# A change to a kernel

A Trainium2 kernel in raw Bass. Each change is traced through the code before it is run; then its result is given, and at the end why.

## The inputs

From the reference program:

~~~python
D_MODEL = 1024
BATCH = 1
SEQ = 512
DEPTH = 2
GRID_W = 64
CTX_LEN = 256
MIX_W = D_MODEL
DA_HEAD_DIM = 64
DA_W = MIX_W // 2
DA_HEADS = DA_W // (2 * DA_HEAD_DIM)
FN_W = MIX_W - DA_W
FN_GROUPS = 4
FN_GW = FN_W // FN_GROUPS
Q_BLOCK = 128
ROPE_THETA = 10000.0
ROPE_AXIS_DIM = DA_HEAD_DIM // 2
HY_FILTER_EMB = 33
HY_FILTER_HIDDEN = 64
HY_DECAY_TARGET = 1e-2
HY_FAST_DECAY = 0.3
HY_SLOW_DECAY = 1.5
FFN_HIDDEN = ((8 * D_MODEL // 3 + 127) // 128) * 128
N_MOD = 6
LN_EPS = 1e-5
F32 = jnp.float32
N_MIXERS = 2
N_HEADS = 8
HEAD_DIM = D_MODEL // N_HEADS
CHUNK = 64
N_GROUPS = 4
EXPERTS_PER_GROUP = 8
N_EXPERTS = N_GROUPS * EXPERTS_PER_GROUP
TOP_K = 2
D_EXPERT = D_MODEL // 2
MOE_BLOCK = 128
EPS = 1e-6
_drawn_inputs = setup_inputs
def setup_inputs(seed=0):
    out = dict(first_inputs(seed))
    for name, value in second_inputs(seed + 1).items():
        if name != "x":
            out[name + "_2"] = value
    return out
def setup_inputs(seed=0):
    import zlib
    import numpy as np
    out = dict(_drawn_inputs(seed))
    spreads = {}
    factors = {'ffn_conv_b': 3.782,
     'da_lam_q2': 2.94,
     'da_subln_g': 8.0,
     'hy_conv_b': 3.182,
     'hy_f_b1': 3.11,
     'hy_f_freq': 4.501,
     'ctx_2': 3.297,
     'c_ctx_2': 4.459,
     'onorm_a_2': 3.862}
    for name, (base, spread) in spreads.items():
        noise = np.random.default_rng([zlib.crc32(name.encode()), seed]).standard_normal(out[name].shape)
        drawn = base * np.exp(spread * noise) if base else spread * noise
        out[name] = jnp.asarray(drawn.astype(out[name].dtype))
    for name, factor in factors.items():
        out[name] = (out[name] * factor).astype(out[name].dtype)
    return out
~~~

## The kernel

This version passes the check below. Parts that the changes do not touch are left out, as marked.

~~~python
import math
from contextlib import ExitStack
import numpy as np
import concourse.bass as bass
from concourse import mybir
F32 = mybir.dt.float32
F32R = mybir.dt.float32r
I32 = mybir.dt.int32
U32 = mybir.dt.uint32
ALU = mybir.AluOpType
ACT = mybir.ActivationFunctionType
AX = mybir.AxisListType
# ... lines 13 to 15 left out
KD = D // P
T = 512
TC = 256
# ... lines 19 to 26 left out
NTC = TC // P
NTA = NT + NTC
KEYS = TC + T
# ... lines 30 to 36 left out
_VECTORS = (
    [(f"mod_b{i}", 48) for i in range(2)]
    + [(f"{n}{i}", 8) for n in ("ln1_g", "ln1_b", "ln2_g", "ln2_b") for i in range(2)]
# ... lines 40 to 56 left out
def _const_layout():
    at = 0
    for name, n in (("ident", P), ("ones", P), ("one_over_d", P), ("one_over_p", P), ("swap", P),
# ... lines 60 to 65 left out
def _constants():
# ... lines 67 to 73 left out
    put("one_over_d", 1.0 / D)
# ... lines 75 to 113 left out
    out = {"const": c, "masks": masks, "rope": rope, "fm_cs": cs, "fm_l": fl, "hy_fwd": fwd, "hy_pair": pair,
           "hy_back": back, "hy_z": z, "hy_decay": decay}
    return {k: np.ascontiguousarray(v, dtype=np.float32) for k, v in out.items()}
class Core:
    def __init__(self, nc, d, stack):
        self.nc, self.d = nc, d
        self.stack = stack
        parts = (("fixed", 0, RING0), ("ring", RING0, W0), ("work", W0, ARENA))
        with ExitStack() as names:
            self.typed = {n: names.enter_context(nc.sbuf_tensor(n + "_rounded", [P, b - a], F32R)) for n, a, b in parts}
        self.areas = [(a, b, stack.enter_context(nc.sbuf_tensor(n, [P, b - a], F32))) for n, a, b in parts]
        self.ps = stack.enter_context(nc.psum_tensor("psum", [P, 8, 512], F32))
        self.kept = {}
        self.stage_end = self.sem("stage_end")
        self.slab_in = [self.sem(f"slab_in{i}") for i in range(SLOTS)]
        self.slab_out = [self.sem(f"slab_out{i}") for i in range(SLOTS)]
        self.slabs = []
        self.arrivals = [0] * SLOTS
        self.norms = self.centred = 0
        self.x = self.view(X0, KD, T)
        self.h = self.view(H0, KD, T)
        self.hc = self.view(HC0, KD, TC)
    def shared(self, name, n):
        if name not in self.kept:
            self.kept[name] = [self.sem(name), 0]
        s, base = self.kept[name]
        self.kept[name][1] += n
        return s, base
# ... lines 142 to 160 left out
    def const(self, name):
        a, n = _CONST_COLS[name]
        return self.columns(CONST0 + a, n)
# ... lines 164 to 172 left out
    def ada(self, layer, what, m):
        a = ADA0 + 64 * layer + 8 * what + m
# ... lines 175 to 198 left out
RING0 = HC0 + KD * TC
# ... lines 200 to 207 left out
    def __init__(self, core):
        self.c = core
# ... lines 210 to 214 left out
class Load(Stage):
    def __init__(self, core):
        super().__init__(core)
        self.loaded, _ = core.shared("loaded", 64)
    def scalar(self, act):
        c, d = self.c, self.c.d
        act.dma_start(c.view(CONST0, NCONST), d["const"]).then_inc(self.loaded, 16)
# ... lines 222 to 231 left out
class ContextFetch:
    def __init__(self, core):
        self.c = core
        self.loaded, self.base = core.shared("loaded", 16)
    def fetch(self, act):
        act.dma_start(self.c.hc, self.c.d["ctx2_t"].rearrange("(k p) t -> p k t", p=P)).then_inc(self.loaded, 16)
    def wait(self, act):
        act.wait_ge(self.loaded, self.base + 16)
class Modulation(Stage):
    def __init__(self, core, layer, w, bias, cond, cond_ctx, acc=None, slabs=(0, 12)):
        super().__init__(core)
        self.layer, self.bias, self.w = layer, bias, w
        self.acc = W0 if acc is None else acc
        self.first, self.slabs = slabs[0], slabs[1] - slabs[0]
        self.jobs = [[(cond, 4 * s)] + ([(cond_ctx, 48 + 4 * s)] if cond_ctx and s < 4 else []) for s in range(*slabs)]
        self.n = []
        if acc is None:
            for s in range(self.slabs):
                self.add_slab()
        self.summed, self.base = core.shared("mod_summed", self.before(self.slabs))
        self.turned, _ = core.shared("mod_turned", self.before(self.slabs))
# ... lines 253 to 257 left out
    def vector_slab(self, dve, s):
# ... lines 259 to 269 left out
        for k in range(1, KD):
            dve.drain()
            for cond, acc in pairs:
                ins = dve.scalar_tensor_tensor(out=acc, in0=w[:, k, :], scalar=c.par(cond, k), in1=acc,
                                               op0=ALU.mult, op1=ALU.add)
                if k == KD - 1:
                    ins.then_inc(self.summed, 1)
        c.used(dve.drain(), self.n[s])
    def tensor_slab(self, pe, s):
        c = self.c
        q = self.before(s)
        for i, (_, col) in enumerate(self.jobs[s]):
            pe.wait_ge(self.summed, self.base + q + i + 1)
            for j in range(4):
                ins = pe.matmul(c.ps[:, 7, col + j:col + j + 1], c.view(self.acc + 512 * ((q + i) % 4) + 128 * j, P),
                                c.const("ones")[:, 0:1], start=True, stop=True)
            ins.then_inc(self.turned, 1)
    def finish(self, dve):
        c = self.c
        dve.wait_ge(self.turned, self.base + self.before(self.slabs))
        out = c.view(ADA0 + 64 * self.layer, 64)
# ... lines 291 to 307 left out
class Gains(Stage):
    def __init__(self, core, layer, gain, what):
        super().__init__(core)
        self.args = layer, gain, what
    def vector(self, dve):
        layer, gain, what = self.args
        v = self.c.view(ADA0 + 64 * layer + 8 * what, 8)
        dve.tensor_tensor(v, v, self.c.pars(gain), ALU.mult)
class Norm(Stage):
    def __init__(self, core, src, dst, tokens, centre, scale, shift, scratch=None, after=None):
        super().__init__(core)
        self.scratch = W0 if scratch is None else scratch
        self.src, self.dst, self.t, self.centre = src, dst, tokens, centre
        self.scale, self.shift = scale, shift
        self.after, self.next = after, None
        self.pe, self.pe0 = core.shared("norm_pe", 2 if centre else 1)
        self.dve, self.dve0 = core.shared("norm_dve", (KD if centre else 0) + 1 + KD)
        self.act, self.act0 = core.shared("norm_act", KD + 1)
        if centre:
            self.mean_done, self.dve_inv = self.pe0 + 1, self.dve0 + KD + 1
        else:
            self.mean_done, self.dve_inv = None, self.dve0 + 1
        self.var_done = self.pe0 + (2 if centre else 1)
        self.tiles, self.tiles0 = core.shared("x_tile", KD)
        self.root = core.view(self.scratch + 512 * KD, tokens)
        self.bank = 1 if centre else 0
        self.behind = 1 if centre else UNITS + 1
    def follow(self, stage, first):
        self.next, self.first = stage, first
    def wait_tile(self, eng, k):
        if self.after:
            eng.wait_ge(self.tiles, self.after.tiles0 + k + 1)
# ... lines 340 to 344 left out
    def mean_tile(self, pe, k):
        self.wait_tile(pe, k)
        ins = pe.matmul(self.c.ps[:, 0, 0:self.t], self.c.const("one_over_d"), self.src[:, k, :],
# ... lines 348 to 350 left out
    def var_tile(self, pe, k):
        pe.wait_ge(self.act, self.act0 + k + 1)
        ins = pe.matmul(self.c.ps[:, self.bank, 0:self.t], self.c.const("one_over_d"),
# ... lines 354 to 356 left out
    def tensor(self, pe):
        c = self.c
        began = self.after is not None and self.after.leads
# ... lines 360 to 387 left out
    def square(self, act, k):
        if not self.centre:
            self.wait_tile(act, k)
        src = self.dst if self.centre else self.src
        act.activation(self.c.view(self.scratch + 512 * k, self.t), src[:, k, :], ACT.Square).then_inc(self.act, 1)
    def scalar(self, act):
# ... lines 394 to 396 left out
        for k in range(KD):
            if self.centre:
                act.wait_ge(self.dve, self.dve0 + k + 1)
                self.square(act, k)
            elif self.after is None or not self.after.leads or k >= KD - UNITS - 1:
                self.square(act, k)
# ... lines 403 to 405 left out
        for k in range(KD):
# ... lines 407 to 412 left out
            ins.then_inc(self.tiles, 1)
            if self.next:
                act.wait_ge(self.tiles, self.tiles0 + k + 1)
# ... lines 416 to 424 left out
        ins = pe.matmul(out, c.rounded(w), c.rounded(x), start=(start and i == 0), stop=(stop and i == 2))
    return ins
class Parts:
    def __init__(self, core, src, src_high, count, units):
        self.c = core
        self.src = [(v[:, k, :], h[:, k, :]) for v, h in zip(src, src_high) for k in range(KD)]
        self.units = units
        self.raised, self.raised0 = core.shared("parts_raised", len(self.src))
        self.cut, self.cut0 = core.shared("parts_cut", len(self.src) + 1)
        self.made, self.made0 = core.shared("parts_high", count)
        self.low, self.low0 = core.shared("parts_low", count - 1)
# ... lines 436 to 450 left out
    def make_high(self, act, u, w, full, done):
        if full:
            act.wait_ge(full, done)
# ... lines 454 to 464 left out
    def first_two(self, pe, outs, ws):
        self.ready(pe, 0)
        self.ready(pe, 1)
        last = []
        for k in range(KD):
            self.ready_source(pe, k)
            x, x_high = self.src[k]
            last = [three(self.c, pe, outs[u], self.unit_high(u)[:, k, :], ws[u][:, k, :], x_high, x,
                          k == 0, k == KD - 1) for u in range(2)]
        return last
# ... lines 475 to 484 left out
class Project(Stage):
    def __init__(self, core, w, src, gate, keep, room):
        super().__init__(core)
        self.gate, self.keep = gate, keep
        self.norm, self.leads, self.route = None, True, None
        self.tiles, self.tiles0 = core.shared("x_tile", KD)
        self.n = [core.slab(k_slab(w, 512 * s, 512 * s + 512)) for s in range(2)]
        self.full, self.base = core.shared("tile_full", KD)
        self.parts = Parts(core, [src], [core.view(room, KD, T)], KD, unit_ring(core, room + KD * T, UNITS))
# ... lines 494 to 505 left out
    def scalar(self, act):
        c = self.c
        if self.route:
            self.route.fetch(act)
# ... lines 510 to 514 left out
        for m in range(UNITS, KD):
# ... lines 516 to 518 left out
            if not self.norm.centre and m > UNITS:
                self.norm.square(act, m - UNITS - 1)
    def vector(self, dve):
# ... lines 522 to 530 left out
        for m in range(KD):
# ... lines 532 to 534 left out
            dve.scalar_tensor_tensor(out=c.x[:, m, :], in0=c.ps[:, m, :], scalar=self.gate(m),
                                     in1=c.x[:, m, :], op0=ALU.mult, op1=ALU.add).then_inc(self.tiles, 1)
# ... lines 537 to 550 left out
class AttentionIn(Stage):
    BESIDE = [2, 5, 8, 12, 14, 17, 19, 20]
    def __init__(self, core, side):
        super().__init__(core)
        self.side = side
        w = core.d["da_w_in"][0]
        self.n = {}
        for s, kind in enumerate("qkfv"):
            at = 512 * "qkvf".index(kind)
            self.n[kind] = core.slab(k_slab(w, at, at + 512))
            for _ in range((1, 2, 2, 3)[s]):
                side.add_slab()
        self.rope_in, self.swapped, self.table = core.sem("rope_in"), core.sem("rope_swapped"), core.sem("rope_table")
        self.tiles = [("q", m) for m in range(4)] + [("k", m) for m in range(4)] + [("kc", m) for m in range(4)]
        self.tiles += [("f", m) for m in range(4)] + [("v", t) for t in range(NTA)]
        self.full, self.base = core.shared("tile_full", len(self.tiles))
        self.free, self.freed = core.shared("tile_used", len(self.tiles))
        self.h_high, self.hc_high = core.view(A_HIGH, KD, T), core.view(A_V + 512 * NTC, KD, TC)
        self.v_high = core.view(A_UNIT, KD, 512)
        self.parts = Parts(core, [core.h, core.hc], [self.h_high, self.hc_high], 16, unit_ring(core, A_UNIT, 4))
# ... lines 571 to 582 left out
    def tensor(self, pe):
        c = self.c
        def swap(r):
            pe.wait_ge(self.rope_in, r + 1)
            pe.matmul(c.ps[:, 4 + r % 2, :], c.const("swap"), c.view(A_RAW + 512 * (r % 2), T),
                      start=True, stop=True).then_inc(self.swapped, 1)
        for i, (kind, m) in enumerate(self.tiles):
# ... lines 590 to 601 left out
            else:
                u = {"q": 0, "k": 4, "kc": 4, "f": 8}[kind] + m
                x_high, x, n = (self.hc_high, c.hc, TC) if kind == "kc" else (self.h_high, c.h, T)
# ... lines 605 to 638 left out
    def vector(self, dve):
# ... lines 640 to 642 left out
        def rotate(r):
            m = r % 4
            dst = c.view(A_Q + T * m, T) if r < 4 else c.view(A_K + KEYS * m + TC, T)
# ... lines 646 to 651 left out
        for i, (kind, m) in enumerate(self.tiles):
# ... lines 653 to 659 left out
            elif kind == "kc":
                dve.tensor_copy(c.view(A_K + KEYS * m, TC), ps[:, 0:TC]).then_inc(self.free, 1)
# ... lines 662 to 672 left out
class Attention(Stage):
    TILES = HEADS * NT
    def __init__(self, core):
        super().__init__(core)
        self.lam_in = core.shared("att_lam_in", 0)[0]
        (self.lam_prod, self.lam_sum, self.lam_exp, self.scores, self.negmax, self.exp,
         self.probs, self.turned, self.copied, self.out, self.kept, self.std, self.scaled, self.opened) = (
            core.sem("att_" + n) for n in ("lam_prod", "lam_sum", "lam_exp", "scores", "negmax",
                "exp", "probs", "turned", "copied", "out", "kept", "std", "scaled", "opened"))
        self.tables = core.sem("fm_table")
        self.lam4 = core.view(A_SMALL, 4)
        self.lamp = core.view(A_SMALL + 4, 2)
        self.lame = core.view(A_SMALL + 6, 2)
        self.lamc = core.view(A_SMALL + 8, 1)
        self.mxs = core.view(A_SMALL + 40, 2, 2)
        self.nms = core.view(A_SMALL + 12, 2, 2)
        self.sms = core.view(A_SMALL + 16, 2, 2)
        self.gain = core.view(A_SMALL + 20, 1)
        self.ms = core.view(A_SMALL + 22, self.TILES)
        self.raw = core.view(A_RAW_OUT, self.TILES, P)
        self.cs = core.view(A_FM, 256)
        self.l = core.view(A_FM + 256, 2, NT, T)
# ... lines 695 to 741 left out
    def tensor(self, pe):
        c = self.c
        pe.wait_ge(self.lam_prod, 1)
        pe.matmul(c.ps[:, 7, 0:2], c.const("ones")[0:64, :], self.lamp[0:64, :], start=True, stop=True)\
# ... lines 746 to 751 left out
        for i in range(self.TILES):
# ... lines 753 to 756 left out
            for kt in range(NTA):
                if kt == 4 and i:
                    pe.wait_ge(self.kept, i)
                ins = pe.transpose(c.ps[:, 6 + kt // 4, P * (kt % 4):P * (kt % 4) + P],
                                   self.e(i, 0)[:, P * kt:P * kt + P], c.const("ident"))
# ... lines 762 to 816 left out
    def turn(self, pe):
        for h in range(HEADS):
            pe.wait_ge(self.scaled, h + 1)
            for t in range(NT):
                ins = pe.transpose(self.c.ps[:, h, P * t:P * t + P], self.raw[:, NT * h + t, :], self.c.const("ident"))
# ... lines 822 to 826 left out
class FourierMix(Stage):
    def __init__(self, core, attention):
        super().__init__(core)
        self.attention = attention
        self.full, self.free, self.done = (core.sem("fm_" + n) for n in ("full", "free", "done"))
        self.cs, self.l = attention.cs, attention.l
        self.ab = core.view(A_K, NT, 4, 256)
    def tensor(self, pe):
# ... lines 835 to 844 left out
        for g in range(4):
# ... lines 846 to 851 left out
            ins.then_inc(self.done, 1)
    def vector(self, dve):
# ... lines 854 to 859 left out
        for g in range(4):
            if g == 2:
                self.attention.finish(dve)
            dve.wait_ge(self.done, g + 1)
# ... lines 864 to 874 left out
class FfnIn(Stage):
    def __init__(self, core, i, side):
# ... lines 877 to 889 left out
        self.tiles = [(s, q) for s in range(NF // 2) for q in range(4)]
# ... lines 891 to 895 left out
    def unit(self, j):
        s, q = self.tiles[j]
# ... lines 898 to 903 left out
    def tensor(self, pe):
        c = self.c
        for j, (s, q) in enumerate(self.tiles):
# ... lines 907 to 920 left out
    def scalar(self, act):
        c, i = self.c, self.i
        def make_high(j, done):
            if j < 2 * NF:
                if j % 4 == 0:
                    c.arrived(act, self.n[j // 4])
                self.parts.make_high(act, j, self.unit(j), self.full if done else None, done)
        make_high(2, 0)
        for j, (s, q) in enumerate(self.tiles):
# ... lines 930 to 944 left out
    def vector(self, dve):
# ... lines 946 to 949 left out
        for j, (s, q) in enumerate(self.tiles):
# ... lines 951 to 967 left out
class FfnOut(Stage):
    def __init__(self, core, i, gate):
        super().__init__(core)
        self.gate, self.leads, self.ahead = gate, False, None
        self.tiles, self.tiles0 = core.shared("x_tile", KD)
        w = core.d["ffn_w_out"][i]
        self.n = [core.slab(row_slab(w, 512 * s, min(512 * s + 512, FFN))) for s in range(6)]
        self.full, self.base = core.shared("tile_full", KD)
        self.cut, self.cut0 = core.shared("parts_cut", NF)
        self.low, self.low0 = core.shared("parts_low", NF)
        self.made, self.made0 = core.shared("parts_high", NF)
        self.free, self.free0 = core.shared("parts_free", NF - 1)
        self.raised, self.raised0 = core.shared("parts_raised", NF)
# ... lines 981 to 1003 left out
    def scalar(self, act):
        c = self.c
        for kt in range(NF):
# ... lines 1007 to 1012 left out
            if kt == 8 and self.ahead:
                self.ahead.fetch(act)
    def vector(self, dve):
# ... lines 1016 to 1023 left out
        for m in range(KD):
            dve.wait_ge(self.full, self.base + m + 1)
            dve.scalar_tensor_tensor(out=c.x[:, m, :], in0=c.ps[:, m, :], scalar=self.gate(m),
                                     in1=c.x[:, m, :], op0=ALU.mult, op1=ALU.add).then_inc(self.tiles, 1)
# ... lines 1028 to 1038 left out
class HyenaFilter(Stage):
    def __init__(self, core):
        super().__init__(core)
        (self.inputs, self.tables, self.lin, self.reduced, self.sine, self.raw, self.windowed,
         self.absolute, self.summed, self.sumdiff, self.spec, self.spec_out) = (
            core.sem("hyf_" + n) for n in ("inputs", "tables", "lin", "reduced", "sine", "raw", "windowed",
                "absolute", "summed", "sumdiff", "spec", "spec_out"))
# ... lines 1046 to 1058 left out
        self.abs, self.total = core.view(HC0, 2, D), core.view(Y_BUF, D)
        core.hy_norm = core.view(ADA0 + 256 - 16, KD)
        self.k = core.view(Y_K, 2, NT, D)
    def fetch(self, act):
        d, s = self.c.d, self.inputs
        act.dma_start(self.z[0:33, :], d["hy_z"]).then_inc(s, 16)
        w4 = d["hy_f_w4"][0].rearrange("p (a b n) -> p a b n", a=2, b=2)
        for b in range(2):
            cols, rows = slice(HID * b, HID * b + HID), slice(HID * b, HID * b + HID)
            act.dma_start(self.w1[0:33, cols], d["hy_f_w1"][0]).then_inc(s, 16)
            act.dma_start(self.w23[0:HID, 0, cols], d["hy_f_w2"][0]).then_inc(s, 16)
            act.dma_start(self.w23[0:HID, 1, cols], d["hy_f_w3"][0]).then_inc(s, 16)
            act.dma_start(self.w4[rows], w4[:, :, b, :]).then_inc(s, 16)
            for i, n in enumerate(("hy_f_b1", "hy_f_b2", "hy_f_b3", "hy_f_freq")):
                act.dma_start(self.vec[rows, i:i + 1], d[n].rearrange("a (p b) -> (a p) b", b=1)).then_inc(s, 16)
    def scalar(self, act):
# ... lines 1075 to 1077 left out
        for layer in range(3):
            act.wait_ge(self.reduced, layer + 1)
            act.activation(self.hid, self.arg, ACT.Sin).then_inc(self.sine, 1)
        for i in range(2 * NT):
# ... lines 1082 to 1084 left out
            if i >= 2:
                act.wait_ge(self.summed, i - 1)
            act.activation(self.abs[:, i % 2, :], src, ACT.Abs).then_inc(self.absolute, 1)
    def vector(self, dve):
# ... lines 1089 to 1092 left out
        for layer in range(3):
            dve.wait_ge(self.lin, layer + 1)
            dve.tensor_scalar(arg, c.ps[:, 0, :], self.vec[:, layer:layer + 1], freq, ALU.add, ALU.mult)
# ... lines 1096 to 1122 left out
        for j in range(8):
# ... lines 1124 to 1134 left out
            if j == 0:
                dve.tensor_copy(self.total, self.abs[:, 0, :]).then_inc(self.summed, 1)
            else:
                dve.tensor_tensor(self.total, self.total, self.abs[:, j % 2, :], ALU.add).then_inc(self.summed, 1)
# ... lines 1139 to 1141 left out
    def tensor(self, pe):
# ... lines 1143 to 1145 left out
        for layer in range(2):
            pe.wait_ge(self.sine, layer + 1)
            pe.matmul(c.ps[:, 0, :], self.w23[0:HID, layer, :], self.hid[0:HID, :], start=True, stop=True)\
# ... lines 1149 to 1172 left out
        pe.wait_ge(self.summed, 2 * NT)
        for m in range(KD):
            ins = pe.matmul(c.ps[:, 7, m:m + 1], self.total[:, P * m:P * m + P], c.const("ones")[:, 0:1],
# ... lines 1176 to 1179 left out
    def __init__(self, core, side):
        super().__init__(core)
        self.side = side
        w = core.d["hy_w_in"][0]
        self.order = [m for part in (1, 2, 0) for m in range(8 * part, 8 * part + 8)]
        self.n = []
        side.add_slab()
        for s in range(6):
            self.n.append(core.slab(k_slab(w, P * self.order[4 * s], P * self.order[4 * s] + 512)))
            side.add_slab()
            if s < 5:
                side.add_slab()
        self.full, self.full0 = core.shared("tile_full", 24)
        self.centre, self.centre0 = core.shared("tile_centre", 24)
        self.conv, self.conv0 = core.shared("tile_used", 24)
        self.parts = Parts(core, [core.h], [core.view(Y_TAB, KD, T)], 24, unit_ring(core, HC0, 2))
# ... lines 1196 to 1256 left out
class HyenaConv(Stage):
    def __init__(self, core):
        super().__init__(core)
        (self.table, self.turned, self.turned_out, self.spec, self.prod, self.y, self.y_out) = (
            core.sem("hyc_" + n) for n in ("table", "turned", "turned_out", "spec", "prod", "y", "y_out"))
        self.v, self.x0 = core.view(Y_HB, KD, T), core.view(Y_HF, KD, T)
        self.vt = core.view(Y_VT, NT, D)
        self.tab = core.view(Y_TAB, 2, NT, T)
        self.k = core.view(Y_K, 2, NT, D)
        self.back = core.view(HC0, 2, 2, T)
        self.made = core.view(Y_BUF, 4, T)
        core.mix = self.x0
# ... lines 1269 to 1271 left out
    def tensor(self, pe):
        c = self.c
        for i in range(8):
# ... lines 1275 to 1277 left out
            for m in range(4):
                ins = pe.transpose(c.ps[:, i % 4, P * m:P * m + P], self.v[:, 4 * half + m, P * t:P * t + P],
                                   c.const("ident"))
# ... lines 1281 to 1353 left out
    def __init__(self, core):
        super().__init__(core)
        w = core.d["w_in_b_2"][0]
        self.order = [m for part in (1, 2, 0) for m in range(8 * part, 8 * part + 8)]
        self.n = [core.slab(k_slab(w, P * self.order[4 * s], P * self.order[4 * s] + 512)) for s in range(6)]
        self.full, self.full0 = core.shared("tile_full", 24)
        self.free, self.free0 = core.shared("tile_used", 24)
        self.parts = Parts(core, [core.h], [core.view(B_END, KD, T)], 24, unit_ring(core, B_END + KD * T, UNITS))
# ... lines 1362 to 1445 left out
class DeltaGates:
    def __init__(self, core):
        self.c = core
        self.n = core.slab(k_slab(core.d["w_in_a_2"][0], 4 * D, 4 * D + 32))
        (self.rows, self.full, self.sigmoid, self.shifted, self.soft, self.gate, self.turned) = (
            core.sem("gate_" + n) for n in ("rows", "full", "sigmoid", "shifted", "soft", "gate", "turned"))
        self.rowed, self.rowed0 = core.shared("route_rowed", 1)
        v = core.view
        self.g, self.beta, self.gcum = v(G_G, NTA, 16), v(G_BETA, NTA, 16), v(G_GC, NTA, 16)
        self.t1, self.t2 = v(G_T1, NTA, 16), v(G_T2, NTA, 16)
        self.alog, self.dt = v(G_ROW, 16), v(G_ROW + 16, 16)
        self.kept = v(G_LANE + LANE, KEYS)
        self.ba = core.ps[:, 2, 0:32 * NTA].rearrange("p (t n) -> p t n", n=32)
    def fetch(self, act):
        c, d = self.c, self.c.d
        act.dma_start(self.alog, d["a_log_a_2"].rearrange("a b c -> (a b c)").partition_broadcast(P)).then_inc(self.rows, 16)
        act.dma_start(self.dt, d["dt_bias_a_2"].rearrange("a b c -> (a b c)").partition_broadcast(P)).then_inc(self.rows, 16)
        act.dma_start(c.view(G_MASK, 14 * P), d["masks"]).then_inc(self.rows, 16)
    def tile(self, pe, k, ctx):
        c = self.c
        src, bank, n = (c.hc, 1, TC) if ctx else (c.h, 0, T)
# ... lines 1467 to 1470 left out
        dve.tensor_copy(self.kept[0:32, :], self.c.pair(0, KEYS)[0:32, :]).then_inc(self.rowed, 1)
    def turn(self, pe):
        c = self.c
        pe.wait_ge(self.rowed, self.rowed0 + 1)
        for t in range(NTA):
            at = T + P * t if t < NTC else P * (t - NTC)
            ins = pe.transpose(c.ps[:, 2, 32 * t:32 * t + 32], self.kept[0:32, at:at + P], c.const("ident")[0:32, 0:32])
        ins.then_inc(self.turned, 1)
    def row(self, v):
        return v.unsqueeze(1).to_broadcast([P, NTA, 16])
    def shift(self, dve):
        dve.wait_ge(self.rows, 48)
        dve.wait_ge(self.turned, 1)
        dve.tensor_tensor(self.t1, self.ba[:, :, 16:32], self.row(self.dt), ALU.add).then_inc(self.shifted, 1)
    def rates(self, act):
        act.wait_ge(self.rows, 48)
        act.activation(self.alog, self.alog, ACT.Exp)
        act.wait_ge(self.shifted, 1)
        act.activation(self.t2, self.t1, ACT.Abs)
        act.drain()
        act.activation(self.t2, self.t2, ACT.Exp, scale=-1.0)
        act.drain()
        act.activation(self.t2, self.t2, ACT.Ln, bias=self.c.eps(2)).then_inc(self.soft, 1)
        act.activation(self.beta, self.ba[:, :, 0:16], ACT.Sigmoid).then_inc(self.sigmoid, 1)
    def decay(self, dve):
        dve.wait_ge(self.soft, 1)
        dve.scalar_tensor_tensor(out=self.t1, in0=self.t1, scalar=0.0, in1=self.t2, op0=ALU.max, op1=ALU.add)
        dve.drain()
        dve.tensor_tensor(self.t1, self.t1, self.row(self.alog), ALU.mult)
        dve.drain()
        dve.tensor_scalar(self.g, self.t1, -1.0, None, ALU.mult).then_inc(self.gate, 1)
    def sum(self, pe):
        pe.wait_ge(self.gate, 1)
        pe.matmul(self.c.ps[:, 3, 0:96], self.c.const("cum_f"), self.c.view(G_G, 96), start=True, stop=True)
        pe.matmul(self.c.ps[:, 3, 96:192], self.c.const("cum_b"), self.c.view(G_G, 96), start=True, stop=True)\
            .then_inc(self.turned, 1)
    def keep_sums(self, dve):
        dve.wait_ge(self.sigmoid, 1)
        dve.wait_ge(self.turned, 2)
        for b in range(2):
            dve.tensor_copy(self.gcum[:, :, 8 * b:8 * b + 8],
                            self.c.ps[:, 3, 96 * b:96 * b + 96].rearrange("p (t n) -> p t n", n=16)[:, :, 8 * b:8 * b + 8])
class DeltaIn(Stage):
    def __init__(self, core, layer, context, gates, heads):
        super().__init__(core)
# ... lines 1516 to 1522 stand in the diff
        return self.c.view(G_LANE + (512 * KD + 256 * k if ctx else 512 * k), TC if ctx else T)
# ... lines 1524 to 1534 stand in the diff
            self.gates.tile(pe, k, False)
        self.heads.project(pe, 0, 0, range(KD))
        for k in range(KD):
            pe.wait_ge(self.tiles, self.tiles0 + KD + k + 1)
            self.gates.tile(pe, k, True)
# ... lines 1540 to 1551 stand in the diff
        act.activation(self.root_c, c.ps[:, 3, 0:TC], ACT.Sqrt, bias=c.eps(1)).then_inc(self.squared, 1)
# ... lines 1553 to 1566 stand in the diff
            act.wait_ge(self.tiles, self.tiles0 + KD + k + 1)
            heads.lift(act, k, True)
    def vector(self, dve):
        c, heads, full = self.c, self.heads, self.gates.full
        def normed(i, root, src, dst):
            dve.wait_ge(self.squared, self.squared0 + 2 * KD + i + 1)
            dve.reciprocal(root, root)
            dve.drain().then_inc(self.normed, 1)
            for k in range(KD + 2):
                if k < KD:
                    dve.tensor_tensor(dst[:, k, :], src[:, k, :], root, ALU.mult).then_inc(self.normed, 1)
# ... lines 1578 to 1583 stand in the diff
class DeltaHeads(Stage):
    PER = {"slab": 64, "full": 6, "centre": 5, "conv": 5, "silu": 5, "square": 3, "sumsq": 4,
           "std": 2, "root": 2, "unit": 2, "turned": 2, "turned_out": 2, "cols": 2, "rows": 2, "grown": 2, "tt": 2, "eg": 1,
           "flat": 2, "kk": 3, "qk": 1, "m1": 2, "side": 1, "mt": 10, "a": 12, "a_out": 24, "x": 12, "upd": 13,
           "z": 12, "r": 12, "vn": 12, "vn_out": 13, "vnd": 12, "su": 12, "s": 13, "o": 1,
           "end": 3}
    def __init__(self, core, gates):
        super().__init__(core)
        self.gates = gates
        self.s = {n: core.sem("dn_" + n) for n in self.PER}
        v = core.view
        self.z, self.q, self.k, self.v = v(G_Z, T), v(G_Q, T), v(G_K, KEYS), v(G_V, KEYS)
        self.kt, self.vt = v(G_KT, NTA, P), v(G_VT, NTA, P)
        self.g, self.beta, self.gcum, self.kd, self.gl = (v(G_COL + 12 * i, 2, NTA) for i in range(5))
        self.eg, self.bg = v(G_EG, 2, NTA), v(G_EG + 12, 2, NTA)
        self.kz = v(G_VT, KEYS)
        self.settled = core.shared("expert_settled", 0)[0]
        self.order = [[0, 1, 2, 3, 4, 5], [1, 0, 5, 4, 3, 2]]
        self.o = v(G_O, T)
        self.taps = v(G_TAPS, 3, 3)
        self.z_now = v(G_MIX + KD * T, T)
        self.root = v(G_MIX + KD * T + T, 14)
        core.mix = v(G_MIX, KD, T)
        self.before = len(core.slabs)
        slots = [RING0 + SLOT * ((self.before + i) % SLOTS) for i in range(SLOTS)]
        self.slab_high = v(slots[1], 4, KD, P)
        self.src = {False: (v(slots[2], KD, T), core.h, T), True: (v(slots[3] + KD * TC, KD, TC), core.hc, TC)}
        self.raised, self.raised0 = core.shared("parts_raised", 2 * KD)
        self.cut, self.cut0 = core.shared("parts_cut", 2 * KD)
        self.made, self.made0 = core.shared("parts_high", 4 * DHEADS)
        self.low, self.low0 = core.shared("parts_low", 4 * DHEADS)
    def weight_high(self, act, h, part):
        self.wait(act, h, "slab", 64)
        high(self.c, act, self.slab_high[:, part], self.slab_dst()[:, part]).then_inc(self.made, 1)
    def lift(self, act, k, ctx):
        x_high, x, _ = self.src[ctx]
        high(self.c, act, x_high[:, k, :], x[:, k, :]).then_inc(self.raised, 1)
    def lower(self, dve, k, ctx):
        x_high, x, _ = self.src[ctx]
        dve.wait_ge(self.raised, self.raised0 + (KD if ctx else 0) + k + 1)
        low(self.c, dve, x[:, k, :], x_high[:, k, :]).then_inc(self.cut, 1)
# ... lines 1625 to 1635 left out
    def pool_head(self, pool, h):
        s = self.s
        def scores(l):
# ... lines 1639 to 1641 left out
            pool.tensor_tensor(qk, qk, self.lane(l, L_M, KEYS)[:, TC:KEYS], ALU.mult)
        def grown(l):
            last = P - 1 if l == 0 else 0
            g = self.lane(l, L_KBG, KEYS)
            self.wait(pool, h, "grown", l + 1)
            pool.tensor_tensor(self.lane(l, L_QD, T), self.q, g[:, TC:KEYS], ALU.mult)
            pool.tensor_copy(self.gl[:, l, :], g.rearrange("p (t n) -> p t n", n=P)[:, :, last])
# ... lines 1649 to 1678 left out
    def wait_mixed(self, eng, h, name, n):
        first = {"cols": 1, "square": 2, "sumsq": 2, "std": 1, "root": 1}[name]
# ... lines 1681 to 1702 left out
    def tensor(self, pe):
        self.project(pe, 0, 1, range(KD))
        self.gates.turn(pe)
        for i in range(2, 5):
            self.project(pe, 0, i, range(KD))
        self.gates.sum(pe)
# ... lines 1709 to 1715 left out
    def vector(self, dve):
        self.load_taps(dve, 0)
        self.convolve(dve, 0, 0)
        self.gates.shift(dve)
        for i in range(1, 3):
            self.convolve(dve, 0, i)
        self.gates.decay(dve)
        for i in range(3, 5):
            self.convolve(dve, 0, i)
        self.gates.keep_sums(dve)
# ... lines 1726 to 1730 left out
    def scalar(self, act):
        for i in range(3):
            self.evacuate(act, 0, i)
        self.gates.rates(act)
# ... lines 1735 to 1758 left out
    def lengths(self, pe, h, squares, roots):
        c, ident = self.c, self.c.const("ident")
        self.wait(pe, h, "conv", 5)
        for i, (at, n) in enumerate(((0, NTA), (NTA, NT))):
            pe.wait_ge(self.s["square"], squares + i + 1)
            for t in range(n):
                ins = pe.matmul(c.ps[:, 6, at + t:at + t + 1], self.lane(i, L_L, n, P)[:, t, :],
                                c.const("ones")[:, 0:1], start=True, stop=True)
# ... lines 1767 to 1773 left out
    def turn_values(self, pe, h):
        self.wait(pe, h, "conv", 5)
        self.wait(pe, h, "silu", 5)
        for t in range(NTA):
            ins = pe.transpose(self.c.pair(4, KEYS)[:, P * t:P * t + P], self.v[:, P * t:P * t + P], self.c.const("ident"))
        ins.then_inc(self.s["turned"], 1)
    def turn_keys(self, pe, h):
        self.wait(pe, h, "unit", 2)
        for t in range(NTA):
            ins = pe.transpose(self.c.pair(6, KEYS)[:, P * t:P * t + P], self.k[:, P * t:P * t + P], self.c.const("ident"))
# ... lines 1784 to 1790 left out
    def evacuate(self, act, h, i):
# ... lines 1792 to 1796 left out
        if i < 5:
            act.activation(self.dest(i), c.ps[:, 4 + i % 4, 0:TC if ctx else T], ACT.Copy, scale=self.col(1, part))\
# ... lines 1799 to 1804 left out
    def convolve(self, dve, h, i):
        part, ctx = self.TILES[i]
        self.wait(dve, h, "centre", i + 1)
        conv3(dve, self.dest(i), self.c.ps[:, 4 + i % 4, :], self.col(0, part), self.col(2, part), TC if ctx else T)\
# ... lines 1809 to 1814 left out
    def squares(self, act, h):
        act.drain()
        for i, v in enumerate((self.k, self.q)):
            act.activation(self.lane(i, L_L, (KEYS, T)[i]), v, ACT.Square).then_inc(self.s["square"], 1)
# ... lines 1819 to 1833 left out
    def tensor_head(self, pe, h, more):
        c, s = self.c, self.s
        ident = c.const("ident")
        def decays(l):
            for t in range(NTA):
                ins = pe.matmul(c.pair(4 * l, KEYS)[:, P * t:P * t + P], self.g[:, l, t:t + 1].to_broadcast([P, P]),
                                c.const(("cum_f", "cum_b")[l]), start=True, stop=True)
# ... lines 1841 to 1938 left out
        self.wait_mixed(pe, h, "square", 3 if more else 1)
        for t in range(NT):
            ins = pe.matmul(c.ps[:, 0, t:t + 1], self.lane(0, L_T, NT, P)[:, t, :], c.const("one_over_p")[:, 0:1],
# ... lines 1942 to 1951 left out
    def dest(self, i):
        return (self.q, self.k[:, 0:TC], self.k[:, TC:KEYS], self.v[:, 0:TC], self.v[:, TC:KEYS])[i]
    def col(self, tap, part):
        return self.taps[:, tap, part:part + 1]
    def scalar_head(self, act, h, more):
# ... lines 1957 to 2007 left out
        act.activation(self.lane(0, L_T, T), self.o, ACT.Square).then_inc(s["square"], 1)
# ... lines 2009 to 2012 left out
    def vector_head(self, dve, h, more):
# ... lines 2014 to 2020 left out
        for l in range(2):
            tri = c.const(("cum_f", "cum_b")[l]).unsqueeze(1).to_broadcast([P, NT, P])
# ... lines 2023 to 2026 left out
        ident = c.const("ident").unsqueeze(1).to_broadcast([P, NTA, P])
# ... lines 2028 to 2030 left out
        def decayed(l):
            last = P - 1 if l == 0 else 0
            self.wait(dve, h, "flat", l + 1)
            dve.tensor_copy(self.kd[:, l, :], self.lane(l, L_M, NTA, P)[:, :, last])
# ... lines 2035 to 2134 left out
class Route(Stage):
# ... lines 2136 to 2169 left out
    def fetch(self, act):
        d = self.c.d
        act.dma_start(self.rw[:, :, 0:GROUPS], d["router_g_2"][self.i].rearrange("(k p) n -> p k n", p=P)).then_inc(self.w, 16)
        act.dma_start(self.rw[:, :, GROUPS:36], d["router_e_2"][self.i].rearrange("(k p) n -> p k n", p=P)).then_inc(self.w, 16)
# ... lines 2174 to 2215 left out
    def tensor(self, pe):
        c = self.c
        pe.wait_ge(self.w, self.base["w"] + 32)
        for k in range(KD):
            pe.wait_ge(self.norm.tiles, self.norm.tiles0 + k + 1)
# ... lines 2221 to 2223 left out
        for t in range(NT):
            ins = pe.transpose(c.ps[:, 7, 36 * t:36 * t + 36], self.lg_rows[0:36, P * t:P * t + P],
                               c.const("ident")[0:36, 0:36])
        ins.then_inc(self.logits, 1)
        for i in range(8):
# ... lines 2229 to 2231 left out
            for m in range(4):
                ins = pe.transpose(c.ps[:, i % 4, P * m:P * m + P], c.h[:, 4 * half + m, P * t:P * t + P], c.const("ident"))
            ins.then_inc(self.turned, 1)
        pe.wait_ge(self.hot_done, self.base["hot_done"] + 1)
        pe.matmul(c.ps[:, 5, 0:32 * (NT + 1)], c.const("ones"), self.sums.rearrange("p t e -> p (t e)"),
                  start=True, stop=False, skip_group_check=True)
        ins = pe.matmul(c.ps[:, 5, 0:32 * NT], c.const("before"), self.both.rearrange("p t e -> p (t e)"),
                        start=False, stop=True, skip_group_check=True)
        ins.then_inc(self.rank, 1)
    def vector(self, dve):
        c, new = self.c, self.new
        iota = c.const("iota")
# ... lines 2244 to 2324 left out
        dve.tensor_tensor_scan(ends, c.const("ones")[:, 0:EXPERTS], nb, 0.0, ALU.mult, ALU.add)
# ... lines 2326 to 2344 left out
class Experts(Stage):
# ... lines 2346 to 2388 left out
    def sync(self, sp):
        sp.wait_ge(self.route.planned, self.route.base["planned"] + 1)
        first, more = self.steps(sp)
        def load(step, i, o, j, fresh=False, after=None):
# ... lines 2393 to 2396 left out
            if after:
                sp.wait_ge(after, 16 * i + 16)
# ... lines 2399 to 2477 left out
    def tensor(self, pe):
        c = self.c
        ident = c.const("ident")
# ... lines 2481 to 2668 left out
class Combine(Stage):
    def __init__(self, core, i, gate):
        super().__init__(core)
        self.i, self.gate, self.leads = i, gate, False
        self.tiles, self.tiles0 = core.shared("x_tile", KD)
        self.rows, self.rows0 = core.shared("combine_rows", 16 * NT)
        self.sum, self.sum0 = core.shared("combine_sum", NT)
        self.turned, self.turned0 = core.shared("combine_turned", KD)
        self.y = core.view(W0, NT, 2, D)
# ... lines 2678 to 2681 left out
    def vector(self, dve):
# ... lines 2683 to 2690 left out
        for m in range(KD):
            dve.wait_ge(self.turned, self.turned0 + m + 1)
            dve.scalar_tensor_tensor(out=c.x[:, m, :], in0=c.ps[:, m, :], scalar=self.gate(m), in1=c.x[:, m, :],
                                     op0=ALU.mult, op1=ALU.add).then_inc(self.tiles, 1)
    def tensor(self, pe):
        c = self.c
        pe.wait_ge(self.sum, self.sum0 + NT)
        for m in range(KD):
            for t in range(NT):
                ins = pe.transpose(c.ps[:, m, P * t:P * t + P], self.y[:, t, 0, P * m:P * m + P], c.const("ident"))
            ins.then_inc(self.turned, 1)
class Store(Stage):
    def __init__(self, core):
        super().__init__(core)
        self.stored, self.base = core.shared("loaded", 16)
    def scalar(self, act):
        act.dma_start(self.c.d["out"].rearrange("(k p) t -> p k t", p=P), self.c.h).then_inc(self.stored, 16)
        act.wait_ge(self.stored, self.base + 16)
def stages(core):
    c, d = core, core.d
    out = []
    def add(s, joined=False):
        s.joined, s.index = joined, len(out)
        s.number = sum(not q.joined for q in out)
        out.append(s)
        return s
    def g(layer, what):
        return lambda m: c.ada(layer, what, m)
    def p(name):
        return lambda m: c.par(name, m)
    add(Load(c))
    for i in range(2):
        if i == 0:
            add(Modulation(c, 0, d["mod_w"][0], "mod_b0", "c", "c_ctx", slabs=(0, 4)))
            add(Loaded(c))
        if i == 1:
            add(ffn.ahead)
        before = add(Norm(c, c.x, c.h, T, True, g(i, 1), g(i, 0), scratch=Y_HF if i else W0), joined=True)
        if i == 0:
            context = add(Norm(c, c.hc, c.hc, TC, True, g(0, 7), g(0, 6)), joined=True)
            mixer = add(AttentionIn(c, Modulation(c, 0, d["mod_w"][0], "mod_b0", "c", None, acc=A_P, slabs=(4, 12))))
            context.follow(mixer, False)
            attention = add(Attention(c), joined=True)
            add(FourierMix(c, attention))
            mix, w = c.view(A_MIX, KD, T), d["da_w_out"][0]
        else:
            mixer = add(HyenaIn(c, Modulation(c, 3, d["ada_w_2"][1], "ada_b1", "c_2", None, acc=Y_ACC)))
            add(HyenaConv(c))
            mix, w = c.mix, d["hy_w_out"][0]
        before.follow(mixer, True)
        project = add(Project(c, w, mix, g(i, 2), ALPHA, room=W0), joined=True)
        norm = project.norm = add(Norm(c, c.x, c.x, T, True, p(f"ln1_g{i}"), p(f"ln1_b{i}"), after=project), joined=True)
        norm = add(Norm(c, c.x, c.h, T, True, g(i, 4), g(i, 3), after=norm), joined=True)
        if i == 0:
            side = Modulation(c, 1, d["mod_w"][1], "mod_b1", "c", None, acc=F_ACC)
        else:
            side = Modulation(c, 2, d["ada_w_2"][0], "ada_b0", "c_2", "c_ctx_2", acc=F_ACC)
        ffn = add(FfnIn(c, i, side))
# ... lines 2749 to 2755 stand in the diff
            add(Gains(c, l, f"norm_mix{i}", 1), joined=True)
            add(Gains(c, l, f"norm_ffn{i}", 4), joined=True)
            add(Gains(c, l, "norm_mix0", 7), joined=True)
            gates = DeltaGates(c)
            heads = DeltaHeads(c, gates)
            add(DeltaIn(c, l, ffn.ahead, gates, heads), joined=True)
            add(heads)
            mix, w = c.mix, d["w_out_a_2"][0]
        else:
            add(Gains(c, l, f"norm_mix{i}", 1), joined=True)
            add(Gains(c, l, f"norm_ffn{i}", 4), joined=True)
            norm = add(Norm(c, c.x, c.h, T, False, g(l, 1), g(l, 0), scratch=B_END + 7 * D, after=combine), joined=True)
            mixer = add(ShortConv(c))
            norm.follow(mixer, True)
            mix, w = c.view(B_Y, KD, T), d["w_out_b_2"][0]
        room = B_END if i else W0
        project = add(Project(c, w, mix, g(l, 2), 1.0, room=room), joined=True)
        project.norm = add(Norm(c, c.x, c.h, T, False, g(l, 4), g(l, 3), scratch=room + 7 * D, after=project), joined=True)
        route = project.route = Route(c, i, project.norm)
        add(route)
        ex = Experts(c, i, ("w1_2", "w3_2", "w2_2"), route)
        ex.at = len(c.slabs)
        add(ex)
        combine = add(Combine(c, i, g(l, 5)), joined=True)
    add(Norm(c, c.x, c.h, T, False, p("final_norm"), None, scratch=B_END + 7 * D, after=combine))
    add(Store(c))
    return out
def build(nc, d):
    with ExitStack() as stack:
        core = Core(nc, d, stack)
        plan = stages(core)
        block = stack.enter_context(nc.Block())
        def meet(eng, s):
            if not s.joined:
                eng.drain().then_inc(core.stage_end, 1)
                eng.wait_ge(core.stage_end, 4 * (s.number + 1))
        @block.sync
        def _(sp):
            n = 0
            for s in plan:
                if isinstance(s, DeltaHeads):
                    while n < s.before:
                        core.load_slab(sp, n)
                        n += 1
                    s.sync(sp)
                if isinstance(s, Experts):
                    while n < s.at:
                        core.load_slab(sp, n)
                        n += 1
                    s.sync(sp)
# ... lines 2806 to 2835 left out
def layout(inputs):
    a = {k: np.asarray(v) for k, v in inputs.items()}
    vec = {}
    for i in range(2):
        vec[f"mod_b{i}"], vec[f"ada_b{i}"] = a["mod_b"][i], a["ada_b_2"][i]
        for n in ("ln1_g", "ln1_b", "ln2_g", "ln2_b"):
# ... lines 2842 to 2877 left out
~~~

## The check

Each version is built for the chip and then run in the instruction-level simulator with its race detector on. The run must end, and the outputs must be finite and agree with the reference within bounds. A version can fail by a data race, a semaphore race, a deadlock, NaN or inf, wrong values, a read of memory that it has not written, or a refusal by the build. The simulator fills memory that was never written with NaN and refuses most reads of bytes that still belong to an earlier tile.

## Change 1, to the kernel above

~~~diff
--- before.py
+++ after.py
@@ -1516,7 +1516,7 @@
         self.layer, self.context, self.gates, self.heads = layer, context, gates, heads
         self.summed, self.summed0 = core.shared("norm_pe", 2)
         self.squared, self.squared0 = core.shared("norm_act", 2 * KD + 2)
-        self.normed, self.normed0 = core.shared("norm_dve", 2 * KD + 2)
+        self.normed, self.normed0 = core.shared("norm_dve", 2 * KD + 4)
         self.tiles, self.tiles0 = core.shared("x_tile", 2 * KD)
         self.root_x, self.root_c = core.view(G_LANE + 768 * KD, T), core.view(G_LANE + 768 * KD + T, TC)
     def square(self, k, ctx):
@@ -1524,11 +1524,9 @@
     def tensor(self, pe):
         c = self.c
         for i in range(2):
-            for k in range(KD):
-                pe.wait_ge(self.squared, self.squared0 + KD * i + k + 1)
-                ins = pe.matmul(c.ps[:, 2 + i, 0:(T, TC)[i]], c.const("one_over_d"), self.square(k, i == 1),
-                                start=(k == 0), stop=(k == KD - 1))
-            ins.then_inc(self.summed, 1)
+            pe.wait_ge(self.normed, self.normed0 + i + 1)
+            pe.matmul(c.ps[:, 2 + i, 0:(T, TC)[i]], c.const("one_over_d"), self.square(0, i == 1), start=True, stop=True)\
+                .then_inc(self.summed, 1)
         c.arrived(pe, self.gates.n)
         for k in range(KD):
             pe.wait_ge(self.tiles, self.tiles0 + k + 1)
@@ -1540,12 +1538,12 @@
         c.used(pe.drain(), self.gates.n)
     def scalar(self, act):
         c, heads = self.c, self.heads
-        self.gates.fetch(act)
         for k in range(KD):
             act.activation(self.square(k, False), c.x[:, k, :], ACT.Square).then_inc(self.squared, 1)
         self.context.wait(act)
         for k in range(KD):
             act.activation(self.square(k, True), c.hc[:, k, :], ACT.Square).then_inc(self.squared, 1)
+        self.gates.fetch(act)
         act.wait_ge(self.summed, self.summed0 + 1)
         act.activation(self.root_x, c.ps[:, 2, :], ACT.Sqrt, bias=c.eps(1)).then_inc(self.squared, 1)
         act.wait_ge(self.summed, self.summed0 + 2)
@@ -1553,14 +1551,14 @@
         for part in range(4):
             heads.weight_high(act, 0, part)
         for k in range(KD):
-            act.wait_ge(self.normed, self.normed0 + k + 2)
+            act.wait_ge(self.normed, self.normed0 + k + 4)
             v = c.h[:, k, :]
             act.activation(v, v, ACT.Identity, scale=c.ada(self.layer, 1, k), bias=c.ada(self.layer, 0, k))\
                 .then_inc(self.tiles, 1)
             act.wait_ge(self.tiles, self.tiles0 + k + 1)
             heads.lift(act, k, False)
         for k in range(KD):
-            act.wait_ge(self.normed, self.normed0 + KD + k + 3)
+            act.wait_ge(self.normed, self.normed0 + KD + k + 5)
             v = c.hc[:, k, :]
             act.activation(v, v, ACT.Identity, scale=c.ada(self.layer, 7, k), bias=c.ada(self.layer, 6, k))\
                 .then_inc(self.tiles, 1)
@@ -1578,6 +1576,14 @@
                 if k >= 2:
                     dve.wait_ge(full, KD * i + k - 1)
                     heads.lower(dve, k - 2, i == 1)
+        for i in range(2):
+            total = self.square(0, i == 1)
+            dve.wait_ge(self.squared, self.squared0 + KD * i + 1)
+            for k in range(1, KD):
+                dve.wait_ge(self.squared, self.squared0 + KD * i + k + 1)
+                dve.tensor_tensor(total, total, self.square(k, i == 1), ALU.add)
+                done = dve.drain()
+            done.then_inc(self.normed, 1)
         normed(0, self.root_x, c.x, c.h)
         normed(1, self.root_c, c.hc, c.hc)
         self.gates.keep_rows(dve)
@@ -2749,7 +2755,7 @@
         norm.follow(ffn, True)
         ffn = add(FfnOut(c, i, g(i, 5)), joined=True)
         ffn.ahead = HyenaFilter(c) if i == 0 else ContextFetch(c)
-        add(Norm(c, c.x, c.x, T, True, p(f"ln2_g{i}"), p(f"ln2_b{i}"), after=ffn), joined=(i == 0))
+        add(Norm(c, c.x, c.x, T, True, p(f"ln2_g{i}"), p(f"ln2_b{i}"), after=ffn), joined=True)
     for i in range(2):
         l = 2 + i
         if i == 0:
~~~

### Trace

1. Hunks in order.
 - Hunk 1: the reservation of `norm_dve` by `DeltaIn` grows from 2*KD+2 = 18 to 2*KD+4 = 20.
 - Hunk 2: PE drops its 8-matmul accumulations in banks 2 and 3. It waits on `normed` and issues one matmul per sum over `square(0, ctx)`.
 - Hunk 3: `gates.fetch` (semaphore `gate_rows`, areas G_ROW and G_MASK) moves behind the sixteen squares.
 - Hunk 4: the ACT waits on `normed` shift by two.
 - Hunk 5: DVE sums the squares in place in `square(0, ctx)`, with drains.
 - Hunk 6: the second `ln2` Norm (i == 1) becomes `joined=True`, which removes one `meet` on `stage_end`.

2. Counts on `norm_dve`, KD = 8. Sum x gives base+1 and sum ctx gives base+2. The drain in `normed(0)` gives 3 and x tiles 0..7 give 4..11. The drain in `normed(1)` gives 12 and ctx tiles give 13..20, so the total is 20, as reserved. ACT waits for x tile k at k+4: k=0 is 4, k=4 is 8, k=7 is 11. For ctx it waits at KD+k+5: k=0 is 13, k=7 is 20. All agree with the increments.

3. Counts on `norm_act`. Squares x give 1..8, squares ctx 9..16, the roots 17 and 18. DVE for i=0 waits 1, then k=1 waits 2, k=7 waits 8. For i=1 it waits 9, then 10..16. `normed` waits 2*KD+i+1 = 17, 18. Each total is met exactly. `norm_pe` is still raised twice.

4. Can the new chain lock up? ACT finishes all 16 squares before it waits on `summed`. DVE needs only those squares. PE needs only `normed` 1 and 2. ACT then gets `summed` and writes the roots, and DVE goes on. `context.wait` depends on a DMA that FfnOut issues at `kt == 8` on ACT, earlier in the same stream. There is no cycle.

5. Is the DVE sum itself ordered? `tensor_tensor(total, total, square(k), ADD)` reads the previous total, and each trip ends in `dve.drain()`. The signal sits on the drain after k = 7, and PE reads `total` only after it. The matmul is `start=True, stop=True` over `one_over_d`, so it gives the mean over 1024 as before, with fp32 sums in another order. Both SBUF inputs span all 128 partitions from the same start, so the quadrant rule is kept.

6. Which barrier did hunk 6 remove: the one in front of the Norm or the one behind it? The `meet` call lies in left-out lines, but the plan narrows it. `Project` is joined and directly follows unjoined `FourierMix`, `HyenaConv`, `DeltaHeads` and `ShortConv`. It is handed only `mix`, with no semaphore handle for its producer. `Combine` is joined and follows unjoined `Experts`, with no printed handle either. Those pairs need a rendezvous at the end of the unjoined stage. A `meet` in front of each unjoined stage would leave them open, and would also put a useless one before `Load`. So a stage meets after its body, and the lost barrier stood between the `ln2` Norm and Gains/DeltaIn.

7. What touches c.x across that seam? The Norm is built as `Norm(c, c.x, c.x, ...)`. Its `scalar` ends in a loop over k whose `ins.then_inc(self.tiles, 1)` is on ACT, so ACT writes c.x[:, 0..7]. The following `act.wait_ge(self.tiles, self.tiles0 + k + 1)` stands under `if self.next`. This Norm has no `follow`, so it is skipped.

8. The next ACT compute is in DeltaIn: `act.activation(self.square(k, False), c.x[:, k, :], ACT.Square)`. For k=0 nothing printed precedes it: no drain, no `x_tile` wait, and hunk 3 has even moved the fetch away. The tile-0 write is eight writes back. At k=4 there are again eight instructions between write and read, and at k=7 likewise. Does distance count as an order? The Trainium skill's VectorE page says a same-engine read-after-write is not made safe by queue order and can read stale data. It names a ScalarE accumulator output used as the next op's `scale`, and says AWS's compiler wants a semaphore for such a dependency. It also says one intervening DVE op removes the measured staleness, so on silicon distance eight may well be harmless. The simulator's detector judges recorded order, though.

9. Could another wait imply completion? Per tile, the Norm's ACT loop waits on DVE work (in left-out lines 407 to 412), and DVE's tile work does not depend on ACT's final affine writes. No increment of the Norm's `x_tile` is awaited before the squares. `context.wait` comes after all eight x squares. The kernel itself waits in like places: DeltaIn's `act.wait_ge(self.tiles, self.tiles0 + k + 1)` before `lift`, the `if self.next` wait, `squares` starting with `act.drain()`, and `wait_tile(act, k)` for uncentred norms. So this read-after-write is unordered: ACT writes c.x, ACT reads c.x.

10. Other accesses that lost the barrier. The squares go to G_LANE, which may lie over the Norm's scratch. ACT's final tile waits for the last DVE tile, which comes after the PE variance and DVE's use of `root`, so those readers are done. The later DVE reads of c.x follow `squared` 17. That closes.

11. Gains on DVE multiplies ADA columns `what` 1, 4 and 7 of layer 2. Their source was `finish` during FfnIn, whose end barrier remains. ACT reads `c.ada` only after `normed` 4, behind several DVE drains. That closes.

12. PSUM: bank 2 was read by FfnOut's DVE for m=2. PE writes it after `normed` 1, later in DVE order. Bank 3 is alike. The Norm's banks 0 and 1 are not written until `gates.tile` after `x_tile`. That closes.

13. The moved fetch: DeltaGates waits 48 on `rows` in `shift` and `rates`, far later, and ACT issues it before it waits on `summed`, so no starvation follows. How `DeltaHeads.sync` and `pool_head` open without the barrier is partly in left-out lines. The printed waits use private `dn_` semaphores.

14. Weighing: semaphore arithmetic, the sum and PSUM are sound. The open place is ACT's Square of c.x directly behind ACT's own writes of c.x, once the rendezvous is gone. It occurs on every schedule, before any output could be compared. The forecast is a data race reported on c.x. The remaining doubt lies in the unseen lines of `Norm.scalar` and in where `meet` is called.

Verdict before the run: it fails with a data race (chance of passing: 24 in 100).

### Result

The version failed with a data race.

~~~text
RaceCondition: Single-core race (core 0)
READ(fixed) without proper synchronization with prior op WRITE(fixed) which is Activation instruction #733, but this READ is only synchronized with Activation instructions through #732.
Prior Instruction I-12692 : ACT Activation wait:S[norm_dve]>=146 out=[dt.float32@fixed_set+2238:[[12478, 128], [1, 512]]] in=[dt.float32@fixed_set+2238:[[12478, 128], [1, 512]], dt.float32@fixed_set+1252:[[12478, 128], [1, 1]], dt.float32@fixed_set+1236:[[12478, 128], [1, 1]], 0] func=ActivationFunctionType.Identity  update:S[x_tile]++1
Current Instruction I-12707 : ACT Activation out=[dt.float32@work_set+8008:[[24338, 128], [1, 512]]] in=[dt.float32@fixed_set+2238:[[12478, 128], [1, 512]], 0, 1, 0] func=ActivationFunctionType.Square  update:S[norm_act]++1
~~~

## Trying a fix

Steps 7 to 9 found it. Prior I-12692 (`norm_dve` >= 146) is the `ln2` Norm's tile 0 write, #733; current I-12707 is DeltaIn's first Square, synchronized only through #732. Hunk 6 exposed it; a wait per tile on the Norm's own `x_tile` counts keeps the barrier out.

~~~diff
--- before.py
+++ after.py
@@ -1540,4 +1540,5 @@
         c, heads = self.c, self.heads
         for k in range(KD):
+            act.wait_ge(self.tiles, self.tiles0 - KD + k + 1)
             act.activation(self.square(k, False), c.x[:, k, :], ACT.Square).then_inc(self.squared, 1)
         self.context.wait(act)
~~~

The Norm reserves the eight `x_tile` counts directly before DeltaIn's base, so `tiles0 - KD + k + 1` counts its tile k. Those increments precede the wait on ACT, so no deadlock arises, and DVE's later reads of c.x follow through `squared`. No reservation changes. The risk left is a second use of the lost barrier in unprinted `DeltaHeads.sync` or `pool_head` lines; passing is likelier. Chance of passing: 80 in 100.

The patched version passed the check.

The run confirms that waiting for the Norm's tile k before Square k removes the race, and no second fault shows; the patched version was not run on a chip. The patch cures the fault, adds no stage rendezvous and undoes no line of the change. No run tested a hunk alone. The forecast's worry about `DeltaHeads.sync` and `pool_head` rested on left-out lines; no fault appeared there.

## Why change 1 failed

A read needs recorded order after the completion of the write, and queue order on one engine does not record it; the detector's message shows this for ACT. Before the change, `meet` supplied the order: `eng.drain().then_inc(core.stage_end, 1)` and the wait behind it ran after the Norm, because `s.joined` was false there. The three `Gains` stages between the Norm and DeltaIn were already joined and the Norm has no `next`, so nothing replaced it.

The Trainium skill's VectorE page agrees that program order on one engine does not make a read-after-write safe. Its staleness was measured for adjacent ops, and one intervening DVE op removed it. Here seven other activations lie between, so harm on a chip is unclear.

The trace in hindsight. The forecast was right, and steps 6 to 9 reach the real cause; step 8 names the exact pair of activations. Step 8 is false where it says "at k=4 there are again eight instructions between write and read" and "at k=7 likewise". Seven activations lie between in each case: three writes and four squares for k=4, seven squares for k=7. Step 6 inferred the place of `meet`, whose call lies in left-out lines, from the plan. The result supports it: a rendezvous in front of the Norm would have left the same pair open in the passing kernel. Steps 7 and 9 leaned on unseen lines of `Norm.scalar`; the message confirms the ACT write with a `norm_dve` wait. The patched version changes none of the sums and counts of steps 2 to 5, and its pass bears them out in the simulator.

To carry over. When a stage barrier is removed by marking a stage `joined`, look for buffers used on both sides of it with a write among the uses, also where both uses are on one engine. As a rule each such pair needs another order, two matmuls or transposes on TensorE apart unless they write one bank and quadrant from different row tiles of one tiling mode: a wait that implies the first use has completed, directly or through other engines, or, where both uses are compute on one engine, an explicit drain between them. For a read after a write on the same engine a drain between them also serves; queue order alone did not count for ACT here.
